# A change to a kernel

A Trainium2 kernel in Tile. Each change is traced through the code before it is run; then its result is given, and at the end why.

## The inputs

From the reference program:

~~~python
D_MODEL = 1024
BATCH = 1
SEQ = 512
DEPTH = 2
N_MEM = 256
POOL_WINDOWS = (2, 4, 8, 16)
POOL_GROUPS = 4
POOL_W = D_MODEL // 2
POOL_GW = POOL_W // POOL_GROUPS
LRU_W = D_MODEL
LRU_HEADS = 8
LRU_HD = LRU_W // LRU_HEADS
CONV_W = 4
LRU_C = 8.0
FOX_HEADS = 8
FOX_HD = 64
FOX_W = FOX_HEADS * FOX_HD
Q_BLOCK = 128
X_HEADS = 4
X_HD = D_MODEL // X_HEADS
D_FF = ((8 * D_MODEL // 3 + 127) // 128) * 128
N_BRANCH = 3
EPS = 1e-6
IN_SIZES = (POOL_W, LRU_W, LRU_W, FOX_W, FOX_W, FOX_W, FOX_HEADS, N_BRANCH * D_MODEL)
IN_W = sum(IN_SIZES)
kernel_name = "hybrid_pool_rglru_fox_macaron_block"
_drawn_inputs = setup_inputs
def setup_inputs(seed: int = 0) -> dict:
    key = jax.random.key(seed)
    ks = iter(jax.random.split(key, 64))
    f32 = jnp.float32
    def dense(shape, fan_in):
        return jax.random.normal(next(ks), shape, f32) * (fan_in ** -0.5)
    def gain(shape):
        return 1.0 + 0.02 * jax.random.normal(next(ks), shape, f32)
    def bias(shape, s=0.01):
        return s * jax.random.normal(next(ks), shape, f32)
    L, D = DEPTH, D_MODEL
    a0 = jax.random.uniform(next(ks), (L, LRU_W), f32, 0.9, 0.999)
    s0 = a0 ** (1.0 / LRU_C)
    lru_lambda = jnp.log(s0) - jnp.log1p(-s0)
    return {
        "x": jax.random.normal(next(ks), (BATCH, SEQ, D), f32),
        "mem": jax.random.normal(next(ks), (BATCH, N_MEM, D), f32),
        "g_ffn1": gain((L, D)),
        "w_ffn1_in": dense((L, D, 2 * D_FF), D),
        "w_ffn1_out": dense((L, D_FF, D), D_FF),
        "g_mix": gain((L, D)),
        "w_in": dense((L, D, IN_W), D),
        "b_f": 2.0 + 0.5 * jax.random.normal(next(ks), (L, FOX_HEADS), f32),
        "b_gate": bias((L, N_BRANCH * D)),
        "w_pool": dense((L, POOL_GROUPS, POOL_GW, POOL_GW), POOL_GW),
        "pool_scale": gain((L, POOL_W)),
        "w_up_a": dense((L, POOL_W, D), POOL_W),
        "conv_w": dense((L, CONV_W, LRU_W), CONV_W),
        "conv_b": bias((L, LRU_W)),
        "w_rg_a": dense((L, LRU_HEADS, LRU_HD, LRU_HD), LRU_HD),
        "b_rg_a": bias((L, LRU_W)),
        "w_rg_x": dense((L, LRU_HEADS, LRU_HD, LRU_HD), LRU_HD),
        "b_rg_x": bias((L, LRU_W)),
        "lru_lambda": lru_lambda,
        "w_up_b": dense((L, LRU_W, D), LRU_W),
        "w_up_c": dense((L, FOX_W, D), FOX_W),
        "w_o": dense((L, D, D), D),
        "g_cross": gain((L, D)),
        "g_mem": gain((L, D)),
        "w_xq": dense((L, D, D), D),
        "w_xkv": dense((L, D, 2 * D), D),
        "w_xo": dense((L, D, D), D),
        "g_ffn2": gain((L, D)),
        "w_ffn2_in": dense((L, D, 2 * D_FF), D),
        "w_ffn2_out": dense((L, D_FF, D), D_FF),
        "g_final": gain((D,)),
    }
def setup_inputs(seed=0):
    import zlib
    import numpy as np
    out = dict(_drawn_inputs(seed))
    spreads = {}
    factors = {'g_ffn1': 4.833,
     'g_mix': 3.309,
     'b_gate': 8.0,
     'pool_scale': 4.954,
     'conv_b': 2.752,
     'b_rg_a': 8.0,
     'b_rg_x': 8.0,
     'g_cross': 8.0,
     'g_mem': 8.0,
     'g_ffn2': 5.83,
     'g_final': 2.766}
    for name, (base, spread) in spreads.items():
        noise = np.random.default_rng([zlib.crc32(name.encode()), seed]).standard_normal(out[name].shape)
        drawn = base * np.exp(spread * noise) if base else spread * noise
        out[name] = __import__('jax').numpy.asarray(drawn.astype(out[name].dtype))
    for name, factor in factors.items():
        out[name] = (out[name] * factor).astype(out[name].dtype)
    return out
~~~

## The kernel

This version passes the check below.

~~~python
import math
from contextlib import ExitStack
import numpy as np
import concourse.bass as bass
import concourse.tile as tile
from concourse import mybir
F32 = mybir.dt.float32
F32R = mybir.dt.float32r
AF = mybir.ActivationFunctionType
ALU = mybir.AluOpType
AX = mybir.AxisListType
P = 128
D = 1024
S = 512
L = 2
KD = D // P
DFF = 2816
KF = DFF // P
NM = 256
EPS = 1e-6
N_HEADS = 8
WINDOWS = (2, 4, 8, 16)
NEG = -1e30
C_XA, C_XB, C_GB, C_Q, C_K, C_V, C_FL, C_G = 0, 512, 1536, 2560, 3072, 3584, 4096, 4104
PCOLS = {}
_n = 0
for _name, _w in (
    ("g_ffn1", 8), ("g_mix", 8), ("g_cross", 8), ("g_mem", 8), ("g_ffn2", 8),
    ("pool_scale", 4), ("conv_w", 32), ("conv_b", 8), ("b_f", 1),
    ("b_gate", 24), ("b_rg_a", 8), ("b_rg_x", 8), ("lru_lambda", 8),
):
    PCOLS[_name] = _n
    _n += _w
NPL = _n
NPAR = L * NPL + KD
K_ID, K_MASK, K_ONES, K_FIX, K_SEL = 0, 128, 256, 384, 448
NCONST = 448 + 8 * P
FF_SPLIT = ((0, 8), (8, 16), (16, 22))
def chunk_order():
    out = []
    for l in range(L):
        def ffn(f):
            for j in range(KF):
                out.append((("a", l, f, j), f"w_ffn{f}_in", ((l * KF + j) * 2) * D, D))
                out.append((("b", l, f, j), f"w_ffn{f}_in", ((l * KF + j) * 2 + 1) * D, D))
            for m in range(KD):
                for c, (k0, k1) in enumerate(FF_SPLIT):
                    out.append((("o", l, f, m, c), f"w_ffn{f}_out",
                                ((l * KD + m) * KF + k0) * P, (k1 - k0) * P))
        def win(kind, i):
            base = {"xa": 0, "xb": 4, "gb": 12, "q": 20, "k": 24, "fl": 28, "gA": 29, "gB": 37, "gC": 45}
            out.append(((kind, l, i), "w_in", (l * 53 + base[kind] + i) * D, D))
        def up(kind, i, kt):
            out.append(((kind, l, i), kind, (l * KD + i) * kt * P, kt * P))
        ffn(1)
        for c in range(4):
            out.append((("v", l, c), "w_v", (l * 4 + c) * D, D))
        win("fl", 0)
        for p in range(4):
            win("k", p)
            win("q", p)
            win("xa", p)
        win("gA", 0)
        win("gA", 1)
        out.append((("wpool", l), "w_pool", l * 512, 512))
        up("w_up_a", 0, 4)
        up("w_up_a", 1, 4)
        for m in range(2, KD):
            win("gA", m)
            up("w_up_a", m, 4)
        for m in range(KD):
            win("xb", m)
            win("gb", m)
            win("gC", m)
            out.append((("rg", l, m), "w_rg", (l * KD + m) * 256, 256))
            up("w_up_c", m, 4)
        win("gB", 0)
        win("gB", 1)
        win("gB", 2)
        for m in range(KD):
            up("w_up_b", m, 8)
            if m + 3 < KD:
                win("gB", m + 3)
        for m in range(KD):
            up("w_o", m, 8)
        for m in range(KD):
            up("w_xk", m, 8)
        for c in range(8):
            out.append((("w_xv", l, c), "w_xv", (l * 8 + c) * D, D))
        for m in range(KD):
            up("w_xq", m, 8)
        for m in range(KD):
            up("w_xo", m, 8)
        ffn(2)
    return out
WEIGHTS = ("w_ffn1_in", "w_ffn1_out", "w_v", "w_in", "w_pool", "w_up_a", "w_rg", "w_up_c",
           "w_up_b", "w_o", "w_xk", "w_xv", "w_xq", "w_xo", "w_ffn2_in", "w_ffn2_out")
class Trunk:
    LEAD_DMA = 3
    LEAD_SPLIT = 2
    SLOTS = 74
    def __init__(self, ctx, tc, t):
        self.tc = tc
        self.nc = tc.nc
        self.t = t
        self.cp = ctx.enter_context(tc.tile_pool(name="cp", bufs=1))
        self.wp = ctx.enter_context(tc.tile_pool(name="wp", bufs=3))
        self.sp = ctx.enter_context(tc.tile_pool(name="sp", bufs=self.SLOTS))
        self.st = ctx.enter_context(tc.tile_pool(name="st", bufs=8))
        self.pp = ctx.enter_context(tc.tile_pool(name="pp", bufs=8, space=bass.MemoryType.PSUM))
        self.uid = 0
        self.chunks = chunk_order()
        self.n_dma = 0
        self.n_split = 0
        self.n_used = 0
        self.raw = {}
        self.split = {}
        self.steps = []
    def nm(self, s):
        self.uid += 1
        return f"{s}_{self.uid}"
    def slot(self, s="s", dt=F32):
        return self.sp.tile([P, S], dt, tag="s", name=self.nm(s))
    def slotr(self, s="r"):
        return self.slot(s, F32R)
    def psum(self, s="ps"):
        return self.pp.tile([P, S], F32, tag="ps", name=self.nm(s))
    def small(self, n=4):
        return self.st.tile([P, n], F32, tag="sm", name=self.nm("sm"))
    def fill(self, upto_dma, upto_split):
        nc = self.nc
        n = len(self.chunks)
        while self.n_dma < min(n, max(upto_dma, upto_split)):
            key, src, c0, w = self.chunks[self.n_dma]
            raw = self.wp.tile([P, w], F32, tag="raw", name=self.nm("raw"), bufs=4)
            nc.sync.dma_start(raw, self.t[src][:, c0:c0 + w])
            self.raw[self.n_dma] = raw
            self.n_dma += 1
        while self.n_split < min(n, upto_split):
            key, src, c0, w = self.chunks[self.n_split]
            raw = self.raw.pop(self.n_split)
            hi = self.wp.tile([P, w], F32R, tag="hi", name=self.nm("hi"), bufs=3)
            lo = self.wp.tile([P, w], F32R, tag="lo", name=self.nm("lo"), bufs=3)
            nc.scalar.activation(hi, raw, AF.Copy)
            nc.vector.tensor_sub(lo, raw, hi)
            self.split[self.n_split] = (hi, lo)
            self.n_split += 1
    def W(self, *key):
        i = self.n_used
        assert self.chunks[i][0] == key, (self.chunks[i][0], key)
        self.fill(i + 1 + self.LEAD_DMA, i + self.LEAD_SPLIT)
        self.fill(0, i + 1)
        self.n_used += 1
        return self.split.pop(i)
    def mm3(self, out, lh, ll, rh, rl, start, stop):
        mm = self.nc.tensor.matmul
        mm(out, lh, rh, start=start, stop=False)
        mm(out, lh, rl, start=False, stop=False)
        mm(out, ll, rh, start=False, stop=stop)
    def hilo(self, src, rows=None):
        hi, lo = self.slotr("h"), self.slotr("l")
        self.nc.scalar.activation(hi, src, AF.Copy)
        self.nc.vector.tensor_sub(lo, src, hi)
        return hi, lo
    def hilo_scaled(self, src, scale):
        hi, lo = self.slotr("h"), self.slotr("l")
        f = AF.Copy if isinstance(scale, float) else AF.Identity
        self.nc.scalar.activation(hi, src, f, scale=scale)
        self.nc.vector.scalar_tensor_tensor(lo, src, scale, hi, ALU.mult, ALU.subtract)
        return hi, lo
    def kt_mm(self, ps, w, rhs, k0, k1, kn, tick=True):
        wh, wl = w
        for k in range(k0, k1):
            self.mm3(ps, wh[:, k * P:(k + 1) * P], wl[:, k * P:(k + 1) * P], rhs[k][0], rhs[k][1],
                     k == 0, k == kn - 1)
            if tick and k == kn // 2 - 1 and kn == 8:
                self.tick()
    def proj(self, key, rhs, kn=KD):
        w = self.W(*key)
        ps = self.psum()
        self.kt_mm(ps, w, rhs, 0, kn, kn)
        self.tick()
        return ps
    def proj_group(self, keys, rhs, kn=KD, late=1):
        ws = [self.W(*k) for k in keys]
        pss = [self.psum() for _ in keys]
        for ps, w in zip(pss, ws):
            self.kt_mm(ps, w, rhs, 0, kn - late, kn, tick=False)
        for ps, w in zip(pss, ws):
            self.kt_mm(ps, w, rhs, kn - late, kn, kn, tick=False)
        return pss
    def tick(self):
        if self.steps:
            self.steps.pop(0)()
    def drain_steps(self):
        while self.steps:
            self.tick()
    def norm_part(self, k, gcol):
        nc = self.nc
        x = self.x[k]
        self.u[k] = self.hilo_scaled(x, self.par[:, gcol + k:gcol + k + 1])
        self.square_part(k)
    def square_part(self, k):
        nc = self.nc
        x = self.x[k]
        if k == 0:
            self.acc = self.slot("acc")
            nc.scalar.activation(self.acc, x, AF.Square)
        else:
            sq = self.slot("sq")
            nc.scalar.activation(sq, x, AF.Square)
            nc.gpsimd.tensor_add(self.acc, self.acc, sq)
    def rstd(self, acc, n, out=None):
        nc = self.nc
        ps = self.psum("stat")
        nc.tensor.matmul(ps[:, :n], self.ones, acc[:, :n], start=True, stop=True)
        r = out if out is not None else self.slot("r")
        sd = self.slot("sd")
        nc.scalar.activation(sd[:, :n], ps[:, :n], AF.Sqrt, bias=self.eps, scale=1.0 / D)
        nc.vector.reciprocal(r[:, :n], sd[:, :n])
        return r
    def setup(self):
        nc = self.nc
        cp = self.cp
        t = self.t
        self.par = cp.tile([P, NPAR], F32, tag="par", name="par")
        nc.scalar.dma_start(self.par, t["par"])
        self.x = []
        for k in range(KD):
            xk = self.slot("x")
            (nc.scalar if k % 2 else nc.sync).dma_start(xk, t["x"][k * P:(k + 1) * P, :])
            self.x.append(xk)
        self.u = [None] * KD
        cst = cp.tile([P, K_SEL], F32, tag="cst", name="cst")
        nc.scalar.dma_start(cst, t["const"][:, :K_SEL])
        self.ident = cst[:, K_ID:K_ID + P]
        self.ones = cst[:, K_ONES:K_ONES + P]
        self.fix = cst[:, K_FIX:K_FIX + 64]
        self.eps = cp.tile([P, 1], F32, tag="eps", name="eps")
        nc.vector.memset(self.eps, EPS)
        for k in range(KD):
            self.norm_part(k, PCOLS["g_ffn1"])
        self.idr = cp.tile([P, P], F32R, tag="idr", name="idr")
        self.maskr = cp.tile([P, P], F32R, tag="maskr", name="maskr")
        self.selr = cp.tile([P, 8 * P], F32R, tag="selr", name="selr")
        nc.scalar.activation(self.idr, self.ident, AF.Copy)
        nc.scalar.activation(self.maskr, cst[:, K_MASK:K_MASK + P], AF.Copy)
        for i in range(2):
            sl = self.slot("sel")
            nc.scalar.dma_start(sl, t["const"][:, K_SEL + i * 512:K_SEL + (i + 1) * 512])
            nc.scalar.activation(self.selr[:, i * 512:(i + 1) * 512], sl, AF.Copy)
        self.xp = []
        for i in range(2):
            xp = cp.tile([P, 16 + S], F32, tag=f"xp{i}", name=f"xp{i}")
            nc.gpsimd.memset(xp[:, :16], 0.0)
            self.xp.append(xp)
        self.xt = []
        for i in range(2):
            xt = cp.tile([P, 16 + S], F32, tag=f"xt{i}", name=f"xt{i}")
            self.xt.append(xt)
        self.n_xp = 0
        self.params()
        self.mem_rstd()
    def pcol(self, name, l, i=0, n=1):
        c = l * NPL + PCOLS[name] + i
        return self.par[:, c:c + n]
    def params(self):
        nc = self.nc
        V = nc.vector
        cp = self.cp
        self.hb = cp.tile([P, L, 40], F32, tag="hb", name="hb")
        lam = cp.tile([P, L * 8], F32, tag="lam", name="lam")
        for l in range(L):
            V.tensor_scalar(self.hb[:, l, :], self.pcol("b_gate", l, 0, 40), 0.5, None, ALU.mult)
            V.tensor_copy(lam[:, l * 8:(l + 1) * 8], self.pcol("lru_lambda", l, 0, 8))
        n = L * 8
        y = cp.tile([P, n], F32, tag="spy", name="spy")
        s = cp.tile([P, n], F32, tag="sps", name="sps")
        s2 = cp.tile([P, n], F32, tag="sps2", name="sps2")
        h = cp.tile([P, n], F32, tag="sph", name="sph")
        nc.scalar.activation(y, lam, AF.Abs)
        nc.scalar.activation(y, y, AF.Exp, scale=-1.0)
        V.tensor_scalar(s, y, 2.0, None, ALU.add)
        V.reciprocal(s, s)
        V.tensor_mul(s, s, y)
        V.tensor_mul(s2, s, s)
        V.tensor_scalar(h, s2, 1.0 / 17.0, None, ALU.mult)
        for d in (15.0, 13.0, 11.0, 9.0, 7.0, 5.0, 3.0):
            V.scalar_tensor_tensor(h, h, 1.0 / d, s2, ALU.add, ALU.mult)
        V.scalar_tensor_tensor(h, h, 1.0, s, ALU.add, ALU.mult)
        V.tensor_scalar(lam, lam, -1.0, 0.0, ALU.mult, ALU.max)
        V.scalar_tensor_tensor(h, h, 2.0, lam, ALU.mult, ALU.add)
        self.p4 = cp.tile([P, n], F32, tag="p4", name="p4")
        self.n4 = cp.tile([P, n], F32, tag="n4", name="n4")
        V.tensor_scalar(self.p4, h, 4.0, None, ALU.mult)
        V.tensor_scalar(self.n4, h, -4.0, None, ALU.mult)
    def mem_load(self):
        out = []
        for c in range(4):
            m = self.slot("mem")
            for j in range(2):
                k = 2 * c + j
                self.nc.sync.dma_start(m[:, j * NM:(j + 1) * NM], self.t["mem"][k * P:(k + 1) * P, :])
            out.append(m)
        return out
    def mem_rstd(self):
        nc = self.nc
        mem = self.mem_load()
        acc = None
        for c in range(4):
            sq = self.slot("sq")
            nc.scalar.activation(sq, mem[c], AF.Square)
            if acc is None:
                acc = sq
            else:
                nc.gpsimd.tensor_add(acc, acc, sq)
        nc.gpsimd.tensor_add(acc[:, :NM], acc[:, :NM], acc[:, NM:])
        self.mem_acc = acc
    def ffn(self, l, f, g_next):
        nc = self.nc
        V = nc.vector
        u = self.u
        pss = self.proj_group([("a", l, f, 0), ("b", l, f, 0)], u)
        r = self.rstd(self.acc, S)
        if l == 0 and f == 1:
            self.r_mem = self.cp.tile([P, NM], F32, tag="rmem", name="rmem")
            self.rstd(self.mem_acc, NM, out=self.r_mem)
        g = []
        for j in range(KF):
            if j:
                psa = self.proj(("a", l, f, j), u)
            else:
                psa = pss[0]
            a = self.slot("fa")
            V.tensor_mul(a, psa, r)
            nc.scalar.activation(a, a, AF.Silu)
            if j:
                psb = self.proj(("b", l, f, j), u)
            else:
                psb = pss[1]
            b = self.slot("fb")
            V.tensor_mul(b, psb, r)
            V.tensor_mul(b, b, a)
            g.append(self.hilo(b))
        for m in range(KD):
            ps = self.psum()
            for c, (k0, k1) in enumerate(FF_SPLIT):
                wh, wl = self.W("o", l, f, m, c)
                for k in range(k0, k1):
                    o = (k - k0) * P
                    self.mm3(ps, wh[:, o:o + P], wl[:, o:o + P], g[k][0], g[k][1], k == 0, k == KF - 1)
            V.scalar_tensor_tensor(self.x[m], ps, 0.5, self.x[m], ALU.mult, ALU.add)
            g_next(m)
    def next_xp(self):
        self.n_xp += 1
        return self.xp[self.n_xp % 2]
    def mixer(self, l):
        nc = self.nc
        V = nc.vector
        A = nc.scalar
        mm = nc.tensor.matmul
        u = self.u
        psv = [self.psum("v") for _ in range(4)]
        for c in range(4):
            wh, wl = self.W("v", l, c)
            for kk in range(2):
                k = 2 * c + kk
                mh, ml = wh[:, kk * S:(kk + 1) * S], wl[:, kk * S:(kk + 1) * S]
                for b in range(4):
                    uh, ul = u[k][0][:, b * P:(b + 1) * P], u[k][1][:, b * P:(b + 1) * P]
                    mm(psv[b], uh, mh, start=(k == 0), stop=False)
                    mm(psv[b], uh, ml, start=False, stop=False)
                    mm(psv[b], ul, mh, start=False, stop=(k == KD - 1))
        r = self.rstd(self.acc, S)
        ps = self.proj(("fl", l, 0), u)
        z, e, ch = self.slot("z"), self.slot("e"), self.slotr("ch")
        V.tensor_mul(z, ps, r)
        V.tensor_scalar(z, z, self.pcol("b_f", l), None, ALU.add)
        A.activation(e, z, AF.Abs)
        A.activation(e, e, AF.Exp, scale=-1.0)
        A.activation(e, e, AF.Ln, bias=1.0)
        V.tensor_scalar(z, z, 0.0, None, ALU.min)
        V.tensor_sub(z, e, z)
        V.memset(e, 1.0)
        V.tensor_tensor_scan(z, e, z, 0.0, ALU.mult, ALU.add)
        V.tensor_copy(ch, z)
        V.tensor_sub(ch[32:64], z[32:64], ch[32:64])
        V.tensor_sub(ch[96:], z[96:], ch[96:])
        heads = {}
        Oh = []
        vparts = []
        def k_evac(ps):
            kf = self.slot("kf")
            V.tensor_mul(kf, ps, r)
            return self.hilo(kf)
        def q_evac(ps):
            qf = self.slot("qf")
            V.scalar_tensor_tensor(qf, ps, 0.125, r, ALU.mult, ALU.mult)
            return self.hilo(qf)
        def v_evac():
            pt = self.psum("rt")
            for b in range(4):
                nc.tensor.transpose(pt[:, b * P:(b + 1) * P], r[:, b * P:(b + 1) * P], self.ident)
            rt = self.small()
            V.tensor_copy(rt, pt.rearrange("p (b c) -> p b c", b=4)[:, :, 0])
            for b in range(4):
                vparts.append(self.hilo_scaled(psv[b], rt[:, b:b + 1]))
        probs = {}
        ptr = {}
        pso = {}
        def score(h, i):
            (qh, ql), (kh, kl) = heads[h // 2]
            e = (h % 2) * 64
            w = (i + 1) * P
            ps = self.psum("sc")
            qs = slice(i * P, (i + 1) * P)
            mm(ps[:, :w], self.selr[e:e + 64, h * P:(h + 1) * P], ch[e:e + 64, :w], start=True, stop=False)
            mm(ps[:, i * P:w], self.idr, self.maskr, start=False, stop=False)
            mm(ps[:, :w], qh[e:e + 64, qs], kh[e:e + 64, :w], start=False, stop=False)
            mm(ps[:, :w], qh[e:e + 64, qs], kl[e:e + 64, :w], start=False, stop=False)
            mm(ps[:, :w], ql[e:e + 64, qs], kh[e:e + 64, :w], start=False, stop=True)
            sm = self.small()
            V.tensor_reduce(sm[:, 0:1], ps[:, :w], AX.X, ALU.max, negate=True)
            p = self.slot("p")
            A.activation(p[:, :w], ps[:, :w], AF.Exp, bias=sm[:, 0:1], accum_out=sm[:, 1:2])
            V.reciprocal(sm[:, 2:3], sm[:, 1:2])
            V.tensor_scalar(p[:, :w], p[:, :w], sm[:, 2:3], None, ALU.mult)
            probs[h, i] = p
        def transp(h, j):
            ps = self.psum("pt")
            for i in range(j, 4):
                o = (i - j) * P
                nc.tensor.transpose(ps[:, o:o + P], probs[h, i][:, j * P:(j + 1) * P], self.ident)
            w = (4 - j) * P
            hi, lo = self.slotr("pth"), self.slotr("ptl")
            A.activation(hi[:, :w], ps[:, :w], AF.Copy)
            V.tensor_sub(lo[:, :w], ps[:, :w], hi[:, :w])
            ptr[h, j] = (hi, lo)
        def pv(h, j):
            p = h // 2
            if j == 0:
                pso[h] = self.psum("o")
            w = (4 - j) * P
            ps = pso[h]
            vh, vl = vparts[j]
            hi, lo = ptr.pop((h, j))
            self.mm3(ps[:, j * P:], vh[:, p * P:(p + 1) * P], vl[:, p * P:(p + 1) * P],
                     hi[:, :w], lo[:, :w], j == 0, j == 3)
            if j == 3:
                if h % 2 == 0:
                    Oh.append((self.slotr("oh"), self.slotr("ol")))
                oh, ol = Oh[p]
                rs = slice((h % 2) * 64, (h % 2) * 64 + 64)
                A.activation(oh[rs], ps[rs], AF.Copy)
                V.tensor_sub(ol[rs], ps[rs], oh[rs])
        def step(n):
            def go():
                if n < 32:
                    score(n // 4, n % 4)
                if 4 <= n < 36:
                    transp((n - 4) // 4, (n - 4) % 4)
                if 5 <= n < 37:
                    pv((n - 5) // 4, (n - 5) % 4)
            return go
        pooled = []
        def pool(ps, g):
            w = WINDOWS[g]
            xp = self.next_xp()
            V.tensor_mul(xp[:, 16:], ps, r)
            src = xp
            d = 1
            i = 0
            while d < w:
                dst = self.xt[i % 2]
                lo = 2 * d - 1
                nc.gpsimd.tensor_add(dst[:, lo:], src[:, lo:], src[:, lo - d:16 + S - d])
                src = dst
                d *= 2
                i += 1
            V.tensor_mul(src[:, 16:32], src[:, 16:32], self.fix[:, g * 16:(g + 1) * 16])
            df = self.slot("d")
            V.scalar_tensor_tensor(df, src[:, 16:], 1.0 / w, xp[:, 16:], ALU.mult, ALU.subtract)
            pooled.append(self.hilo(df))
        def gate(ps, i):
            tg = self.slot("tg")
            V.tensor_mul(tg, ps, r)
            A.activation(tg, tg, AF.Tanh, scale=0.5, bias=self.hb[:, l, i:i + 1])
            return tg
        todo = [step(n) for n in range(37)]
        for p in range(4):
            kk = k_evac(self.proj(("k", l, p), u))
            if p == 0:
                v_evac()
            qq = q_evac(self.proj(("q", l, p), u))
            heads[p] = (qq, kk)
            self.steps += todo[8 * p:8 * p + 8]
            if p == 3:
                self.steps += todo[32:]
            pool(self.proj(("xa", l, p), u), p)
        merged = [None] * KD
        def y_a(m, tg):
            ps = self.proj(("w_up_a", l, m), Aparts, 4)
            merged[m] = tg
            V.scalar_tensor_tensor(tg, tg, 1.0, ps, ALU.add, ALU.mult)
        ga = [gate(self.proj(("gA", l, m), u), m) for m in range(2)]
        wh, wl = self.W("wpool", l)
        Aparts = []
        for g in range(4):
            ps = self.psum()
            self.mm3(ps, wh[:, g * P:(g + 1) * P], wl[:, g * P:(g + 1) * P], pooled[g][0], pooled[g][1],
                     True, True)
            Aparts.append(self.hilo_scaled(ps, self.pcol("pool_scale", l, g)))
        self.tick()
        y_a(0, ga[0])
        y_a(1, ga[1])
        for m in range(2, KD):
            tg = gate(self.proj(("gA", l, m), u), m)
            y_a(m, tg)
        def conv(ps, m):
            xp = self.next_xp()
            V.tensor_mul(xp[:, 16:], ps, r)
            xc = self.slot("xc")
            A.activation(xc, xp[:, 16:], AF.Identity, scale=self.pcol("conv_w", l, 24 + m),
                         bias=self.pcol("conv_b", l, m))
            for k in range(3):
                V.scalar_tensor_tensor(xc, xp[:, 13 + k:13 + k + S], self.pcol("conv_w", l, k * 8 + m), xc,
                                       ALU.mult, ALU.add)
            return xc, self.hilo(xc)
        c1 = 0.044715
        c0 = math.sqrt(2.0 / math.pi)
        def gelu2(ps):
            g1, s2 = self.slot("g1"), self.slot("g2")
            V.tensor_mul(g1, ps, r)
            A.activation(s2, g1, AF.Square)
            V.scalar_tensor_tensor(s2, s2, 1.0 / c1, g1, ALU.add, ALU.mult)
            A.activation(s2, s2, AF.Tanh, scale=c0 * c1)
            V.scalar_tensor_tensor(g1, s2, 1.0, g1, ALU.add, ALU.mult)
            return g1
        def lru(m, xc, xparts, ge):
            wh, wl = self.W("rg", l, m)
            psa, psx = self.psum(), self.psum()
            self.mm3(psa, wh[:, :P], wl[:, :P], xparts[0], xparts[1], True, True)
            self.mm3(psx, wh[:, P:], wl[:, P:], xparts[0], xparts[1], True, True)
            tr, ti, a = self.slot("tr"), self.slot("ti"), self.slot("a")
            A.activation(tr, psa, AF.Tanh, scale=0.5, bias=self.hb[:, l, 24 + m:25 + m])
            A.activation(ti, psx, AF.Tanh, scale=0.5, bias=self.hb[:, l, 32 + m:33 + m])
            p4, n4 = self.p4[:, l * 8 + m:l * 8 + m + 1], self.n4[:, l * 8 + m:l * 8 + m + 1]
            A.activation(a, tr, AF.Exp, scale=n4, bias=n4)
            A.activation(tr, tr, AF.Tanh, scale=p4, bias=p4)
            a2 = self.slot("a2")
            A.activation(a2, a, AF.Square)
            V.scalar_tensor_tensor(a2, a2, 1.0, tr, ALU.add, ALU.mult)
            A.activation(a2, a2, AF.Sqrt, scale=0.25)
            V.scalar_tensor_tensor(ti, ti, 1.0, xc, ALU.add, ALU.mult)
            V.tensor_mul(ti, ti, a2)
            V.tensor_tensor_scan(a2, a, ti, 0.0, ALU.mult, ALU.add)
            V.tensor_mul(a2, a2, ge)
            return self.hilo_scaled(a2, 0.5)
        Bp = []
        for m in range(KD):
            xc, xparts = conv(self.proj(("xb", l, m), u), m)
            ge = gelu2(self.proj(("gb", l, m), u))
            tg = gate(self.proj(("gC", l, m), u), 16 + m)
            Bp.append(lru(m, xc, xparts, ge))
            if m == 0:
                self.drain_steps()
            ps = self.proj(("w_up_c", l, m), Oh, 4)
            V.scalar_tensor_tensor(tg, tg, 1.0, ps, ALU.add, ALU.mult)
            nc.gpsimd.tensor_add(merged[m], merged[m], tg)
        gb = [gate(self.proj(("gB", l, m), u), 8 + m) for m in range(3)]
        mp = []
        for m in range(KD):
            ps = self.proj(("w_up_b", l, m), Bp)
            tg = gb.pop(0)
            V.scalar_tensor_tensor(tg, tg, 1.0, ps, ALU.add, ALU.mult)
            V.tensor_add(tg, tg, merged[m])
            mp.append(self.hilo_scaled(tg, 0.5))
            if m + 3 < KD:
                gb.append(gate(self.proj(("gB", l, m + 3), u), 8 + m + 3))
        def x_add(m, ps):
            V.tensor_add(self.x[m], ps, self.x[m])
            self.norm_part(m, l * NPL + PCOLS["g_cross"])
        self.mem_parts(l)
        pss = self.proj_group([("w_o", l, 0), ("w_o", l, 1)], mp)
        x_add(0, pss[0])
        x_add(1, pss[1])
        for m in range(2, KD):
            x_add(m, self.proj(("w_o", l, m), mp))
    def mem_parts(self, l):
        nc = self.nc
        mem = self.mem_load()
        self.mg = []
        for c in range(4):
            hi, lo = self.slotr("mgh"), self.slotr("mgl")
            for j in range(2):
                cs = slice(j * NM, (j + 1) * NM)
                g = self.pcol("g_mem", l, 2 * c + j)
                nc.vector.tensor_mul(mem[c][:, cs], mem[c][:, cs], self.r_mem)
                nc.scalar.activation(hi[:, cs], mem[c][:, cs], AF.Identity, scale=g)
                nc.vector.scalar_tensor_tensor(lo[:, cs], mem[c][:, cs], g, hi[:, cs], ALU.mult, ALU.subtract)
                self.mg.append((hi[:, cs], lo[:, cs]))
    def cross(self, l):
        nc = self.nc
        V = nc.vector
        A = nc.scalar
        mm = nc.tensor.matmul
        u = self.u
        mg = self.mg
        K = []
        for h in range(4):
            ps = self.psum("xk")
            for c in range(2):
                w = self.W("w_xk", l, 2 * h + c)
                self.kt_mm(ps[:, c * NM:(c + 1) * NM], w, mg, 0, KD, KD)
            K.append(self.hilo(ps))
        Vp = {}
        for hh in range(2):
            pss = [self.psum("xv") for _ in range(2)]
            for c in range(4):
                wh, wl = self.W("w_xv", l, hh * 4 + c)
                for kk in range(2):
                    k = 2 * c + kk
                    mh, ml = wh[:, kk * S:(kk + 1) * S], wl[:, kk * S:(kk + 1) * S]
                    for b in range(2):
                        gh, gl = mg[k][0][:, b * P:(b + 1) * P], mg[k][1][:, b * P:(b + 1) * P]
                        mm(pss[b], gh, mh, start=(k == 0), stop=False)
                        mm(pss[b], gh, ml, start=False, stop=False)
                        mm(pss[b], gl, mh, start=False, stop=(k == KD - 1))
            for b in range(2):
                Vp[hh, b] = self.hilo(pss[b])
        r = self.rstd(self.acc, S)
        Q = []
        O = []
        probs = {}
        ptr = {}
        pso = {}
        def score(h, e):
            ps = self.psum("sc")
            kh, kl = K[h]
            for ii in range(2):
                qs = slice((2 * e + ii) * P, (2 * e + ii + 1) * P)
                os_ = slice(ii * NM, (ii + 1) * NM)
                for c in range(2):
                    qh, ql = Q[2 * h + c]
                    cs = slice(c * NM, (c + 1) * NM)
                    self.mm3(ps[:, os_], qh[:, qs], ql[:, qs], kh[:, cs], kl[:, cs], c == 0, c == 1)
            sm = self.small(8)
            V.tensor_reduce(sm[:, 0:2], ps.rearrange("p (a b) -> p a b", a=2), AX.X, ALU.max, negate=True)
            p = self.slot("p")
            for ii in range(2):
                os_ = slice(ii * NM, (ii + 1) * NM)
                A.activation(p[:, os_], ps[:, os_], AF.Exp, bias=sm[:, ii:ii + 1], accum_out=sm[:, 2 + ii:3 + ii])
            V.reciprocal(sm[:, 4:6], sm[:, 2:4])
            for ii in range(2):
                os_ = slice(ii * NM, (ii + 1) * NM)
                V.tensor_scalar(p[:, os_], p[:, os_], sm[:, 4 + ii:5 + ii], None, ALU.mult)
            probs[h, e] = p
        def transp(h, j):
            ps = self.psum("pt")
            for i in range(4):
                o = (i % 2) * NM + j * P
                nc.tensor.transpose(ps[:, i * P:(i + 1) * P], probs[h, i // 2][:, o:o + P], self.ident)
            ptr[h, j] = self.hilo(ps)
        def pv(h):
            for c in range(2):
                ps = self.psum("o")
                for j in range(2):
                    vh, vl = Vp[h // 2, j]
                    o = (h % 2) * NM + c * P
                    hi, lo = ptr[h, j]
                    self.mm3(ps, vh[:, o:o + P], vl[:, o:o + P], hi, lo, j == 0, j == 1)
                O.append(self.hilo(ps))
        def q_chunk(c):
            ps = self.proj(("w_xq", l, c), u)
            qf = self.slot("qf")
            V.scalar_tensor_tensor(qf, ps, 1.0 / 16.0, r, ALU.mult, ALU.mult)
            Q.append(self.hilo(qf))
        def steps_of(h):
            return [lambda: score(h, 0), lambda: score(h, 1),
                    lambda: (transp(h, 0), transp(h, 1)), lambda: pv(h)]
        q_chunk(0)
        q_chunk(1)
        for h in range(3):
            q_chunk(2 * h + 2)
            self.steps += steps_of(h)
            q_chunk(2 * h + 3)
        keys = [("w_xo", l, 0), ("w_xo", l, 1)]
        ws = [self.W(*k) for k in keys]
        pss = [self.psum() for _ in keys]
        def part(k0, k1):
            for ps, w in zip(pss, ws):
                self.kt_mm(ps, w, O, k0, k1, KD, tick=False)
        score(3, 0)
        self.tick()
        score(3, 1)
        self.tick()
        self.drain_steps()
        part(0, 2)
        transp(3, 0)
        transp(3, 1)
        part(2, 4)
        pv(3)
        part(4, 6)
        part(6, 8)
        def x_add(m, ps):
            V.tensor_add(self.x[m], ps, self.x[m])
            self.norm_part(m, l * NPL + PCOLS["g_ffn2"])
        x_add(0, pss[0])
        x_add(1, pss[1])
        for m in range(2, KD):
            x_add(m, self.proj(("w_xo", l, m), O))
    def run(self, out):
        nc = self.nc
        self.setup()
        for l in range(L):
            self.ffn(l, 1, lambda m: self.norm_part(m, l * NPL + PCOLS["g_mix"]))
            self.mixer(l)
            self.cross(l)
            if l + 1 < L:
                self.ffn(l, 2, lambda m: self.norm_part(m, (l + 1) * NPL + PCOLS["g_ffn1"]))
            else:
                xg = []
                def last(m):
                    self.square_part(m)
                    s = self.slot("xg")
                    c = L * NPL + m
                    nc.scalar.activation(s, self.x[m], AF.Identity, scale=self.par[:, c:c + 1])
                    xg.append(s)
                self.ffn(l, 2, last)
                r = self.rstd(self.acc, S)
                for m in range(KD):
                    e = nc.gpsimd if m % 3 == 2 else nc.vector
                    e.tensor_mul(xg[m], xg[m], r)
                    (nc.scalar if m % 2 else nc.sync).dma_start(out[m * P:(m + 1) * P, :], xg[m])
def hybrid_trunk_kernel(tc, t, out):
    nc = tc.nc
    with ExitStack() as ctx:
        ctx.enter_context(nc.allow_low_precision("operands split into float32r parts"))
        tr = Trunk(ctx, tc, t)
        ctx.enter_context(tc.manual_schedule())
        tr.run(out)
def _cols(w, n0, n):
    k = w.shape[0] // P
    return w[:, n0:n0 + n].reshape(k, P, n).transpose(1, 0, 2)
def _pack(blocks):
    return np.ascontiguousarray(np.concatenate([b.reshape(P, -1) for b in blocks], axis=1))
def lay_out(i):
    i = {k: np.asarray(v) for k, v in i.items()}
    t = {}
    for f in (1, 2):
        wi, wo = i[f"w_ffn{f}_in"], i[f"w_ffn{f}_out"]
        t[f"w_ffn{f}_in"] = _pack([_cols(wi[l], o + j * P, P) for l in range(L) for j in range(KF)
                                   for o in (0, DFF)])
        t[f"w_ffn{f}_out"] = _pack([_cols(wo[l], m * P, P) for l in range(L) for m in range(KD)])
    win = i["w_in"]
    def kblk(w, n0, c):
        return _cols(w[2 * c * P:2 * (c + 1) * P], n0, S)
    t["w_v"] = _pack([kblk(win[l], C_V, c) for l in range(L) for c in range(4)])
    blocks = []
    for l in range(L):
        w = win[l]
        for base, n in ((C_XA, 4), (C_XB, 8), (C_GB, 8), (C_Q, 4), (C_K, 4)):
            blocks += [_cols(w, base + m * P, P) for m in range(n)]
        fl = np.zeros((D, P), w.dtype)
        for o in range(0, P, 32):
            fl[:, o:o + 8] = w[:, C_FL:C_FL + 8]
        blocks.append(_cols(fl, 0, P))
        blocks += [_cols(w, C_G + m * P, P) for m in range(24)]
    t["w_in"] = _pack(blocks)
    t["w_pool"] = _pack([i["w_pool"][l].transpose(1, 0, 2) for l in range(L)])
    t["w_rg"] = _pack([x for l in range(L) for m in range(KD)
                       for x in (i["w_rg_a"][l, m], i["w_rg_x"][l, m])])
    for name in ("w_up_a", "w_up_b", "w_up_c", "w_o", "w_xq", "w_xo"):
        t[name] = _pack([_cols(i[name][l], m * P, P) for l in range(L) for m in range(KD)])
    kv = i["w_xkv"]
    t["w_xk"] = _pack([_cols(kv[l], m * P, P) for l in range(L) for m in range(KD)])
    t["w_xv"] = _pack([kblk(kv[l], D + hh * S, c) for l in range(L) for hh in range(2) for c in range(4)])
    par = np.zeros((P, NPAR), np.float32)
    for l in range(L):
        for name, c in PCOLS.items():
            c += l * NPL
            if name == "b_f":
                for o in range(0, P, 32):
                    par[o:o + 8, c] = i["b_f"][l]
                continue
            v = i[name][l].reshape(-1, P).T
            par[:, c:c + v.shape[1]] = v
    par[:, L * NPL:] = i["g_final"].reshape(-1, P).T
    t["par"] = par
    const = np.zeros((P, NCONST), np.float32)
    const[:, K_ID:K_ID + P] = np.eye(P)
    const[:, K_MASK:K_MASK + P] = np.triu(np.full((P, P), NEG, np.float32), 1)
    const[:, K_ONES:K_ONES + P] = 1.0
    for g, w in enumerate(WINDOWS):
        const[:, K_FIX + g * 16:K_FIX + (g + 1) * 16] = w / np.minimum(np.arange(1, 17), w)
    for h in range(N_HEADS):
        const[h::32, K_SEL + h * P:K_SEL + (h + 1) * P] = 1.0
    t["const"] = const
    t["x"] = np.ascontiguousarray(i["x"][0].T)
    t["mem"] = np.ascontiguousarray(i["mem"][0].T)
    return t
def kernel(**inputs):
    import concourse.bacc as _bacc
    from concourse.bass_utils import run_bass_kernel_spmd as _run
    t = lay_out(inputs)
    nc = _bacc.Bacc("TRN2", target_bir_lowering=False, num_devices=1)
    arrays, args = {}, {}
    for name, a in t.items():
        arrays[f"in_{name}_dram"] = a
        args[name] = nc.dram_tensor(f"in_{name}_dram", a.shape, mybir.dt.from_np(a.dtype),
                                    kind="ExternalInput").ap()
    out = nc.dram_tensor("out_0_dram", (D, S), mybir.dt.from_np(np.dtype("float32")),
                         kind="ExternalOutput").ap()
    with tile.TileContext(nc) as tc:
        hybrid_trunk_kernel(tc, args, out)
    r = _run(nc, [arrays], core_ids=[0])
    return np.ascontiguousarray(np.asarray(r.results[0]["out_0_dram"]).T)[None]
~~~

## The check

Each version is built for the chip and then run in the instruction-level simulator with its race detector on. The run must end, and the outputs must be finite and agree with the reference within bounds. A version can fail by a data race, a semaphore race, a deadlock, NaN or inf, wrong values, a read of memory that it has not written, or a refusal by the build. The simulator fills memory that was never written with NaN and refuses most reads of bytes that still belong to an earlier tile. Tile gives a tile its slot at its first write; tiles of one tag take their slots in the order in which the code first writes them, while other ready work may be reordered; a deadlock over slots is found when the kernel is built.

## Change 1, to the kernel above

~~~diff
--- before.py
+++ after.py
@@ -96,9 +96,9 @@
 WEIGHTS = ("w_ffn1_in", "w_ffn1_out", "w_v", "w_in", "w_pool", "w_up_a", "w_rg", "w_up_c",
            "w_up_b", "w_o", "w_xk", "w_xv", "w_xq", "w_xo", "w_ffn2_in", "w_ffn2_out")
 class Trunk:
-    LEAD_DMA = 3
-    LEAD_SPLIT = 2
-    SLOTS = 74
+    RAWS = 4
+    SPLITS = 3
+    SLOTS = 62
     def __init__(self, ctx, tc, t):
         self.tc = tc
         self.nc = tc.nc
@@ -113,6 +113,7 @@
         self.n_dma = 0
         self.n_split = 0
         self.n_used = 0
+        self.n_free = 0
         self.raw = {}
         self.split = {}
         self.steps = []
@@ -127,29 +128,33 @@
         return self.pp.tile([P, S], F32, tag="ps", name=self.nm(s))
     def small(self, n=4):
         return self.st.tile([P, n], F32, tag="sm", name=self.nm("sm"))
-    def fill(self, upto_dma, upto_split):
+    def fill(self):
         nc = self.nc
         n = len(self.chunks)
-        while self.n_dma < min(n, max(upto_dma, upto_split)):
-            key, src, c0, w = self.chunks[self.n_dma]
-            raw = self.wp.tile([P, w], F32, tag="raw", name=self.nm("raw"), bufs=4)
-            nc.sync.dma_start(raw, self.t[src][:, c0:c0 + w])
+        while self.n_split < min(n, self.n_free + self.SPLITS):
+            i = self.n_split
+            self.load(i + 1)
+            w = self.chunks[i][3]
+            raw = self.raw.pop(i)
+            hi = self.wp.tile([P, w], F32R, tag="hi", name=self.nm("hi"), bufs=self.SPLITS)
+            lo = self.wp.tile([P, w], F32R, tag="lo", name=self.nm("lo"), bufs=self.SPLITS)
+            nc.scalar.activation(hi, raw, AF.Copy)
+            nc.vector.tensor_sub(lo, raw, hi)
+            self.split[i] = (hi, lo)
+            self.n_split += 1
+        self.load(self.n_split + self.RAWS)
+    def load(self, upto):
+        while self.n_dma < min(len(self.chunks), upto):
+            _, src, c0, w = self.chunks[self.n_dma]
+            raw = self.wp.tile([P, w], F32, tag="raw", name=self.nm("raw"), bufs=self.RAWS)
+            self.nc.sync.dma_start(raw, self.t[src][:, c0:c0 + w])
             self.raw[self.n_dma] = raw
             self.n_dma += 1
-        while self.n_split < min(n, upto_split):
-            key, src, c0, w = self.chunks[self.n_split]
-            raw = self.raw.pop(self.n_split)
-            hi = self.wp.tile([P, w], F32R, tag="hi", name=self.nm("hi"), bufs=3)
-            lo = self.wp.tile([P, w], F32R, tag="lo", name=self.nm("lo"), bufs=3)
-            nc.scalar.activation(hi, raw, AF.Copy)
-            nc.vector.tensor_sub(lo, raw, hi)
-            self.split[self.n_split] = (hi, lo)
-            self.n_split += 1
-    def W(self, *key):
+    def W(self, *key, hold=0):
         i = self.n_used
         assert self.chunks[i][0] == key, (self.chunks[i][0], key)
-        self.fill(i + 1 + self.LEAD_DMA, i + self.LEAD_SPLIT)
-        self.fill(0, i + 1)
+        self.n_free = i - hold
+        self.fill()
         self.n_used += 1
         return self.split.pop(i)
     def mm3(self, out, lh, ll, rh, rl, start, stop):
@@ -182,7 +187,7 @@
         self.tick()
         return ps
     def proj_group(self, keys, rhs, kn=KD, late=1):
-        ws = [self.W(*k) for k in keys]
+        ws = [self.W(*k, hold=i) for i, k in enumerate(keys)]
         pss = [self.psum() for _ in keys]
         for ps, w in zip(pss, ws):
             self.kt_mm(ps, w, rhs, 0, kn - late, kn, tick=False)
@@ -685,7 +690,7 @@
             self.steps += steps_of(h)
             q_chunk(2 * h + 3)
         keys = [("w_xo", l, 0), ("w_xo", l, 1)]
-        ws = [self.W(*k) for k in keys]
+        ws = [self.W(*k, hold=i) for i, k in enumerate(keys)]
         pss = [self.psum() for _ in keys]
         def part(k0, k1):
             for ps, w in zip(pss, ws):
~~~

### Trace

1. The diff in order, without judgement.
 - Constants: `LEAD_DMA = 3` and `LEAD_SPLIT = 2` go; `RAWS = 4` and `SPLITS = 3` arrive. `SLOTS` falls from 74 to 62, which sets `bufs` of pool `sp`, whose only tag is "s".
 - `__init__`: `self.n_free = 0` is added.
 - `fill` is rewritten: no arguments, and it splits up to `n_free + SPLITS` chunks (tags "hi", "lo"). `load` is new and issues the `nc.sync` weight DMAs (tag "raw").
 - `W` takes `hold`, sets `self.n_free = i - hold`, and calls `fill()` once.
 - `proj_group` and the `w_xo` part of `cross` pass `hold=i` for their two keys.

2. Space. "raw" has 4 buffers, "hi" 3 and "lo" 3, as before; each chunk is at most 1024 fp32 per partition, 4 KiB. `sp` shrinks from 74 × 2 KiB = 148 KiB to 62 × 2 KiB = 124 KiB. Total space goes down, so no allocation limit is reached here.

3. Do the new names have writers before their readers? `self.chunks[i][3]` is the width `w` of the 4-tuple (key, src, c0, w). `self.raw[i]` is filled by `self.load(i + 1)` before `self.raw.pop(i)`. `n_free` is set in `W` before `fill`. `nc` in `load` is spelled `self.nc`. The operand kinds are unchanged: ScalarE writes `hi`, VectorE writes `lo`, and SP issues the DMA. This closes.

4. Can the split ring of three run past a chunk still to be used? First trip, `W("a",0,1,0)` with i=0: `n_free`=0, so chunks 0, 1 and 2 are split; `load(i + 1)` brings raws 0, 1, 2 one by one, then `self.load(3 + 4)` brings raws 3 to 6. Second key: i=1, hold=1, `n_free`=0, so no chunk is split. Chunk 0's matmuls come later in `proj_group`, and nothing has asked for its slot. Third call, i=2: `n_free`=2, so chunks 3 and 4 are split, taking the slots of chunks 0 and 1, whose matmuls have been written in code by then. This closes.

5. Middle and last trips. For a plain `W` at i, chunk i+2 takes the slot of chunk i-1. Each plain caller finishes with its weights before the next `W`: `proj` runs `kt_mm` first, the FF_SPLIT loop uses `wh, wl` before the next `c`, the "v", `w_xk` and `w_xv` loops do the same, `lru` emits both `mm3` calls, and the `wpool` loop ends before `y_a(0, ga[0])`. The callables run by `tick` contain no `W`. In `cross`, the two `w_xo` chunks are held until `part(6, 8)`, with no `W` between. At the end, `min(n, ...)` bounds the split loop, and `load` is bounded by `len(self.chunks)`. The ring of three holds.

6. The raw ring: after splits up to `n_split`, raws `n_split` to `n_split+3` are outstanding, four in all. Raw number `n_split+3` needs the slot of raw `n_split-1`, which is read by the already emitted `activation` and `tensor_sub`. Inside the split loop, `load(i + 1)` asks for a new raw only when raw i has not yet been loaded, as at the start. This closes too.

7. The question left is `SLOTS = 62`: how many "s" tiles are alive at once in `ffn`? Before it, `setup` takes 8 `x` tiles, and `norm_part` makes 8 pairs `u` (16 tiles) plus `acc`. The "sq" tiles, but for the one kept as `mem_acc`, and the "sel" and "mem" tiles are finished with. In `ffn`, `r = self.rstd(self.acc, S)` takes one tile for `r`; its `sd` dies, and `acc` dies after the ones matmul. `self.r_mem` lies in `cp`, and `mem_acc` ends with its own `rstd`.

8. What holds each until when? `x[m]` is read by `V.scalar_tensor_tensor(self.x[m], ps, 0.5, self.x[m], ...)` after the j loop, so all 8 live. `u` is read by `self.proj(("b", l, f, j), u)` until j=21, so 16 live. `r` is read by every `V.tensor_mul(b, psb, r)`. Each j appends `g.append(self.hilo(b))`, two tiles that are read only in the output loop `for m in range(KD)`. So at the start of trip j, 8 + 16 + 1 + 2j = 25 + 2j tiles are alive.

9. Trips by hand.
 - j=0: 25 tiles, plus `a`, `b` and the pair make 29.
 - j=10: 45, and 49 at its end.
 - j=17: 59; `a` is the 60th and `b` the 61st. `V.tensor_mul(b, b, a)` ends `a`, leaving 60, and the pair makes 62. It just fits, then `b` is released: 61.
 - j=18: 61 at the start; `a` takes slot 62. `V.tensor_mul(b, psb, r)` is the first write of `b`, the 63rd tile.

10. Could any of the 62 be released before that write? `a` is released only after `V.tensor_mul(b, b, a)`, which needs `b` written. `u` has readers at j=19, 20 and 21, whose "fa" and "fb" tiles come later in the same tag order. `g[0]` to `g[17]` have readers in the output loop, which needs `g[21]`'s accumulation group too. `x` waits for that loop. `r` is read by this very write. No accessor that could free a slot precedes the first write of `b`, so the wait is a cycle.

11. Could reordering help? First writes of one tag follow code order, so no later "s" tile can pass `b`, and moving other work forward does not give a release either: the matmuls for `u` at j=21 produce into PSUM tiles that are evacuated through later "fa" tiles. For comparison, 74 slots cover the end of the loop: at j=21 there are 67 tiles before `a`, 69 with `b`, and at most 71 with the pair even if `u` and `a` are counted as still held. That agrees with the old constant.

12. Weighing: the weight pipeline in the new `fill`, `load` and `hold` closes in every place traced. The slot count fails on every schedule, in the first FFN of layer 0, at j=18, where 62 slots are all held and `b` needs a 63rd. The forecast is a deadlock over slots of tag "s", found as the kernel is built.

Verdict before the run: it deadlocks (chance of passing: 3 in 100).

### Result

The version deadlocked.

~~~text
DeadlockException: Deadlock detected!
Tile raw_288_1625 (needed by I-1626, InstDMACopy from kernel.py::150) is waiting for a slot of tag 'raw' of pool 'wp' (bufs=4); all of that tag's slots are held by raw_264_1481, raw_269_1515, raw_276_1553, raw_281_1587.
Tile fb_283_1614 (needed by I-1615, InstTensorTensor from kernel.py::347) is waiting for a slot of tag 's' of pool 'sp' (bufs=62); all of that tag's slots are held by fa_278_1580, h_104_537, h_116_609, h_128_681, h_12_100, h_140_753, h_152_825, h_15_107, h_164_897, h_176_969, h_188_1041, h_18_114, h_200_1113, h_212_1185, h_21_121, h_224_1257, h_236_1329, h_248_1401, h_24_128, h_260_1473, h_272_1545, h_27_135, h_30_142, h_65_315, h_80_393, h_92_465, h_9_94, l_105_538, l_10_95, l_117_610, l_129_682, l_13_101, l_141_754, l_153_826, l_165_898, l_16_108, l_177_970, l_189_1042, l_19_115, l_201_1114, [cut]
If the tiles on a line above must be live at the same time, raise bufs= for their tag or give some of them another tag.
  line 819, in kernel: with tile.TileContext(nc) as tc:
~~~

## Trying a fix

Steps 9 and 10 found this: `fb_283_1614` is `b` of trip j=18, the 63rd live tile of tag "s" (bufs=62). `fa_278_1580` and, in the list as far as it is printed before its cut, `h`/`l` tiles hold slots. `raw_288_1625` comes later in code, likely stalled behind it.

~~~diff
--- before.py
+++ after.py
@@ -99,5 +99,5 @@
     RAWS = 4
     SPLITS = 3
-    SLOTS = 62
+    SLOTS = 74
     def __init__(self, ctx, tc, t):
         self.tc = tc
~~~

The FFN peak is 71 tiles by the count of step 11, so 74 slots cover it, and every later phase allocates "s" tiles as in the passing kernel. Pool `sp` returns to 148 KiB; "raw", "hi" and "lo" keep 4, 3 and 3 buffers, so space equals the passing version. The new `fill`, `load` and `hold` stay. The remaining risk is an ordering fault of the earlier splits that the deadlock hid, which the trace of steps 4 to 6 makes unlikely. Chance of passing: 94 in 100.

The patched version passed the check.

The run confirms that 74 slots cure the deadlock and that the new `fill`, `load` and `hold` pass with three split buffers; it does not show the fewest slots needed, and the patched version was not run on a chip. The forecast's "The FFN peak is 71 tiles" is step 11's upper bound. `psb` of j=21 is the last reader of `u`, and `b` is written after it, so the 16 `u` tiles no longer count when that pair is written. Counted in code order over the j loop, the most alive at once is 68, with the pair of j=20 and again with `a` of j=21. Given up is the lower `SLOTS`.

## Why change 1 failed

Tile gives a tile its slot at its first write, in code order within a tag, as the check's text says. A ring must therefore hold every tile that still awaits a reader which cannot run before the next first write of that tag, plus the tile then written. The code's arithmetic gives 67 tiles at the start of trip 21 and a peak of 68. Before the change, `SLOTS = 74` covered that.

On a chip. The build stops while the instructions are being ordered, so no program exists and nothing reaches a chip.

The trace in hindsight. The forecast was right, by the right cause, and steps 8 to 10 decided it. One step is false in a number. Step 9 says "j=10: 45, and 49 at its end"; at that trip's end `a` and `b` are released, so 25 + 20 + 2 = 47 remain, and the peak, with `a` released before the pair, is 48. Its 29 at j=0 likewise counts `a` beside the pair; the most alive at once by that count is 28. Its j=17 and j=18 figures recount correctly.

The result settles the question of step 11 over reordering: no other work freed a slot. The reason given there does not suffice, though: the PSUM tiles from `psb` of j=18 to `psb` of j=21 are seven, and pool `pp` has eight. What likely holds the later `u` matmuls back is the weight split for j=20, whose `tensor_sub` follows the blocked write in VectorE's code; raw_264_1481, among the held raws, is that chunk.

The closings of the weight rings in steps 4 to 6 stand: the patched version keeps that code, with `SPLITS = 3` and `RAWS = 4`, and passed.

To carry over. When a change lowers `bufs` of a tag shared by many tiles, count the tiles still awaiting a reader at the last trips of the loop that accumulates results, and ask whether anything can be released before the next first write of that tag.
